# Decoder layer with paged attention, retention and mixture-of-experts feed-forward

A Trainium2 kernel in raw Bass, and a series of changes to it. Each change is traced through the code, then its result is given.

One kernel projects 256 prompt tokens and 32 sample tokens, runs paged and prompt attention and retention, then routes tokens through 32 experts in pairs. Each engine has its own program. The tensor engine fills two rings of PSUM banks, one emptied by the scalar engine (`a_full`, `a_empty`) and one by the vector engine (`d_full`, `d_empty`). Cache pages enter `kv[:, j, s, :]` in eight key steps and then eight value steps. In the key steps the sync queue brings sequences 0 to 2 of each group of four and counts on `kv_in[j]`, while the gpsimd queue brings sequence 3 and counts on `kv_pool_in[j]`; the sync queue brings all four value pages. A page buffer is reloaded only after `d_full` or `v_used` shows that the tensor engine has read it.

## The inputs

The reference program's inputs, by name, type and shape:

~~~text
x_prompt: float32 [1, 256, 1024]
x_sample: float32 [8, 4, 1024]
cache_k: float32 [1, 160, 128, 8, 64]
cache_v: float32 [1, 160, 128, 8, 64]
state_ret: float32 [1, 8, 4, 128, 128]
page_table: int32 [8, 16]
norm1_g: float32 [1, 1024]
w_in: float32 [1, 1024, 3584]
ret_norm_g: float32 [1, 512]
w_out: float32 [1, 1024, 1024]
norm2_g: float32 [1, 1024]
router_w: float32 [1, 1024, 32]
router_b: float32 [1, 32]
w_gate_up: float32 [1, 32, 1024, 2048]
b_gate_up: float32 [1, 32, 2048]
w_down: float32 [1, 32, 1024, 1024]
b_down: float32 [1, 32, 1024]
final_norm_g: float32 [1024]
~~~

## The kernel

This version passes the check below. Parts that the changes do not touch are left out, as marked.

~~~python
from contextlib import ExitStack
import numpy as np
import concourse.bass as bass
from concourse import mybir
F32 = mybir.dt.float32
I32 = mybir.dt.int32
U32 = mybir.dt.uint32
ALU = mybir.AluOpType
ACT = mybir.ActivationFunctionType
AXX = mybir.AxisListType.X
P = 128
D = 1024
KC = D // P
LP = 256
NS = 32
SEQS = 8
PAGES = 16
TILES = 3
TOK = LP + NS
COLS = (P, P, NS)
E = 32
F2 = 2048
SLOTS = 64
PAIRS = E // 2
ROUNDS = -(-TOK // SLOTS)
EXTRA = 18
BIG = 1.0e4
NEG = -1.0e30
EPS = 1e-5
RH = 4
MH = 8
SCALE = 64 ** -0.5
KSCALE = 128 ** -0.5
LIMIT = 7.0
ALPHA = 1.702
LOGITS = (4, 6, 4)
HEADS0 = (0, 2, 4, 6, 1, 3, 5, 7)
HEADS1 = (0, 2, 1, 3, 4, 6, 5, 7)
GAMMA = [1.0 - 2.0 ** (-5 - h) for h in range(RH)]
def shape_constants():
    parts = []
    def put(name, a):
        full = np.zeros((P, a.shape[1]), np.float32)
        full[: a.shape[0]] = a
        parts.append((name, full))
# ... lines 46 to 84 left out
    put("before8", np.tile(np.tril(np.ones((8, 8)), -1).reshape(1, 64), (P, 1)))
    put("valid", valid)
    first_late = sum(a.shape[1] for _, a in parts)
    put("iota", np.tile(np.arange(ROUNDS * SLOTS, dtype=np.float32), (P, 1)))
# ... lines 89 to 96 left out
    def __init__(self, banks, full, empty):
        self.banks, self.full, self.empty, self.n, self.base = banks, full, empty, 0, 0
    def bank(self):
        return self.banks[self.n % 2]
    def wait_empty(self, pe):
        if self.n >= 2:
            pe.wait_ge(self.empty, self.base + (self.n - 1))
    def filled(self, instruction):
        instruction.then_inc(self.full, 1)
        self.n += 1
        return self.n
    def wait_full(self, eng):
        eng.wait_ge(self.full, self.base + (self.n + 1))
    def emptied(self, instruction):
        instruction.then_inc(self.empty, 1)
        self.n += 1
        return self.n
    def loop(self, base):
        self.base = base
    def leave(self, passes, per_pass):
        self.base = 0
        self.n += (passes - 1) * per_pass
def build_kernel(nc, t, table, outs):
    with ExitStack() as ctx:
        def sem(name):
            return ctx.enter_context(nc.semaphore(name))
        ncols = table["late"][0]
        late_cols = sum(c for _, c in table.values()) - ncols
        WORDS = 53176
        arena = ctx.enter_context(nc.sbuf_tensor("arena", [P, WORDS], F32))
        psum = ctx.enter_context(nc.psum_tensor("psum", [P, 8, 512], F32))
        def at(start, *dims):
            flat = arena[:, start:start + int(np.prod(dims))]
            if len(dims) == 1:
                return flat
            names = "abcd"[:len(dims)]
            return flat.rearrange(f"p ({' '.join(names)}) -> p {' '.join(names)}",
                                  **dict(zip(names, dims)))
# ... lines 135 to 137 left out
        DN = 16384
# ... lines 139 to 152 left out
        def const(name):
            a, n = table[name]
            return consts[:, a:a + n]
# ... lines 156 to 165 left out
        KV = cur; cur += 8192
        kv = at(KV, 4, 4, 512)
        HT = cur; cur += 2304
        h_t = at(HT, KC, TOK)
        Z = cur; cur += 4608
        z = at(Z, 3, TILES, 512)
        mv_s = at(cur, 512); cur += 512
        SR = cur; cur += 4096
        s_raw = at(SR, 2, PAGES * P)
        Q = cur; cur += 3328
# ... lines 176 to 178 left out
        MX = cur; cur += 2304
# ... lines 180 to 195 left out
        f_gain = at(SR + 3072, D)
        h2_t = at(HT, KC, TOK)
        hn = at(Z, TILES, D)
        out2 = at(Z + 3072, D)
# ... lines 200 to 209 left out
        esel = at(KV + 5760, 2, SLOTS)
        bgu = at(KV + 5888, F2)
        assert KV + 5888 + F2 <= HT
        y_out = hn
        lg = at(Q, TILES, E)
# ... lines 215 to 232 left out
        late = at(Q + 3328 - late_cols, late_cols)
        assert Q + 3328 - late_cols >= Q + 2690
        def late_const(name):
            a, n = table[name]
            return late[:, a - ncols:a - ncols + n]
        iota, earlier, ones = late_const("iota"), late_const("earlier"), late_const("ones")
        rw = at(C0 + table["cos"][0], KC, E)
        rb = at(C0 + table["cos"][0] + KC * E, E)
        assert (KC + 1) * E <= table["cos"][1] + table["sin"][1]
        rankm = at(MX + 288, TILES, E + 2)
        gates = at(MX + 390, TILES, E + 2)
        x_p = t["x_prompt"][0].rearrange("(t p) d -> p t d", p=P)
        x_s = t["x_sample"].rearrange("s i d -> (s i) d")
        w_in = t["w_in"][0].rearrange("(k p) e -> p k e", p=P)
        w_out = t["w_out"][0].rearrange("(k p) e -> p k e", p=P)
        w_gu = t["w_gate_up"][0]
        w_dn = t["w_down"][0]
        ck = t["cache_k"][0].rearrange("n p h d -> n p (h d)")
        cv = t["cache_v"][0].rearrange("n p h d -> n p (h d)")
        n_phys = ck.shape[0]
        BLOCKS = [4, 5, 6, 0, 1, 2, 3]
        SLOT = [0, 1, 2, 0, 1, 2, 0]
        late_in, st2_stored = sem("late_in"), sem("st2_stored")
        consts_in, tables_in, gains_in, pages_in, router_in = map(sem, (
            "consts_in", "tables_in", "gains_in", "pages_in", "router_in"))
        x_in = [sem(f"x_in{i}") for i in range(TILES)]
        win_in = [sem(f"win_in{i}") for i in range(3)]
        kv_in = [sem(f"kv_in{i}") for i in range(4)]
        kv_pool_in = [sem(f"kv_pool_in{i}") for i in range(4)]
        state_in, y_in, fg_in, bias_in = map(sem, ("state_in", "y_in", "fg_in", "bias_in"))
        a_full, a_empty, d_full, d_empty = map(sem, ("a_full", "a_empty", "d_full", "d_empty"))
        act_step, dve_step, pool_step = map(sem, ("act_step", "dve_step", "pool_step"))
        zeroed = sem("zeroed")
        x_rms, x_rstd, x_scaled, qblk_ready = map(sem, ("x_rms", "x_rstd", "x_scaled", "qblk_ready"))
        own_full, own_ready = sem("own_full"), sem("own_ready")
        qk_done, s_evac = sem("qk_done"), sem("s_evac")
        soft_bias, probs_ready, own_probs = map(sem, ("soft_bias", "probs_ready", "own_probs"))
        v_used, o_norm = sem("v_used"), sem("o_norm")
# ... lines 271 to 275 left out
        sig_ready, var_ready, std_ready, ret_ready = map(sem, (
            "sig_ready", "var_ready", "std_ready", "ret_ready"))
        wo_full, y_zero, y_ready, y_std, y_rstd, hn_ready = map(sem, (
            "wo_full", "y_zero", "y_ready", "y_std", "y_rstd", "hn_ready"))
        lg_full, d4_ready, e4_ready, gates_ready, rank_full = map(sem, (
            "lg_full", "d4_ready", "e4_ready", "gates_ready", "rank_full"))
        gt_full, rank_ready, moe_zero = map(sem, ("gt_full", "rank_ready", "moe_zero"))
        over_ready, work_ready = sem("over_ready"), sem("work_ready")
        gu_in = [sem(f"gu_in{i}") for i in range(KC)]
        dn_in = [sem(f"dn_in{i}") for i in range(4)]
        gu_used, dn_used, u_read, esel_ready = map(sem, (
            "gu_used", "dn_used", "u_read", "esel_ready"))
        glu_ready, sigm_ready, a_ready, at_full, at_ready, out_ready = map(sem, (
            "glu_ready", "sigm_ready", "a_ready", "at_full", "at_ready", "out_ready"))
        comb_full, comb_added, sgt_full, sgt_ready = map(sem, (
            "comb_full", "comb_added", "sgt_full", "sgt_ready"))
        lin_ready, selg_eq, qdm_zero = sem("lin_ready"), sem("selg_eq"), sem("qdm_zero")
        sel_ready, selg_ready, xt_full, xt_ready = map(sem, (
            "sel_ready", "selg_ready", "xt_full", "xt_ready"))
        picked_ready = sem("picked_ready")
        sq_ready, f_rstd, yo_ready, stored = map(sem, ("sq_ready", "f_rstd", "yo_ready", "stored"))
        mark = {}
        block = ctx.enter_context(nc.Block())
        def wait_all(engine, marks):
            for semaphore, value in marks:
                engine.wait_ge(semaphore, value)
        def extra_pairs(engine):
            engine.wait_ge(over_ready, 1)
            return engine.value_load(n_over_i[0:1, 0:1], min_val=0, max_val=EXTRA)
        def load_pages(engine, seqs, done, cache, g, i, wait):
            pages = {}
            for s in seqs:
                row = page_sb[0:1, bass.ds(i * 4 + PAGES * (4 * g + s), 4)]
                pages[s] = nc.values_load_multi_w_load_instructions(
                    row, engines=[engine.engine], min_val=0, max_val=n_phys - 1)[1]
            for j in range(4):
                wait(j)
                for s in seqs:
                    engine.dma_start(kv[:, j, s, :], cache[bass.ds(pages[s][j], 1)].rearrange("a p n -> p (a n)"))\
                        .then_inc(done[j], 16)
        SP_SEQS, POOL_SEQS = (0, 1, 2), (3,)
        def k_pages(engine, seqs, done, g, i):
            load_pages(engine, seqs, done, ck, g, i, lambda j: engine.wait_ge(
                d_full, i * 8 + (mark["k_base"] + 32 * g + 2 * j - 6)))
        @block.tensor
        def _(pe):
            A = Ring((0, 1), a_full, a_empty)
            V = Ring((2, 3), d_full, d_empty)
            mm, tr = nc.tensor.matmul, nc.tensor.transpose
            def transposes(ring, blocks, rows=P):
                ring.wait_empty(pe)
                b = ring.bank()
                col = 0
                for src in blocks:
                    m = src.shape[1]
                    last = tr(psum[0:m, b, col:col + rows], src, ident[0:rows, 0:rows])
                    col += rows
                return ring.filled(last)
            def project(b):
# ... lines 335 to 338 left out
                for tile, ring in ((0, A), (1, V)):
                    ring.wait_empty(pe)
                    for k in range(KC):
                        last = mm(psum[:, ring.bank(), :], lhs[:, k, tile * P:(tile + 1) * P],
                                  w[:, k, :], start=k == 0, stop=k == KC - 1)
                    marks.append((ring, ring.filled(last)))
                ring = V if b % 2 else A
                ring.wait_empty(pe)
                for k in range(KC):
                    for j in range(4):
                        last = mm(psum[NS * j:NS * (j + 1), ring.bank(), 0:P],
                                  lhs[:, k, LP:TOK], w[:, k, j * P:(j + 1) * P],
                                  start=k == 0, stop=k == KC - 1)
                marks.append((ring, ring.filled(last)))
                mark[f"block{b}"] = (ring.full, ring.n)
                mark[f"z{b}"] = [(r.empty, n) for r, n in marks]
                return marks
            def evacuated(marks):
                for ring, n in marks:
                    pe.wait_ge(ring.empty, n)
            def z_transposes(slot, sample_ring, before=()):
                got = []
                for tile, ring in ((0, A), (1, V), (2, sample_ring)):
                    r = COLS[tile]
                    n = transposes(ring, [z[0:r, slot, tile, c * P:(c + 1) * P] for c in range(4)], r)
                    got.append((ring, n))
                return got
            pe.sem_inc(qk_done, 2)
# ... lines 367 to 389 left out
            for g in range(2):
                for c in range(4):
                    for s in range(4):
                        last = mm(psum[NS * s:NS * (s + 1), 5, NS * g:NS * (g + 1)],
                                  q_blk[:, 4 * g + s, c, :], mk_t[:, c, LP:TOK],
                                  start=c == 0, stop=c == 3)
            last.then_inc(own_full, 1)
            mark["k_base"] = V.n
            for g in range(2):
                a0, v0 = A.n, V.n
                with pe.Fori(0, 4) as i:
                    A.loop(i * 8)
                    V.loop(i * 8)
                    def scores(j):
                        pe.wait_ge(a_empty, i * 8 + (a0 + 2 * j + 2))
                        pe.wait_ge(d_empty, i * 8 + (v0 + 2 * j + 2))
                        if j == 0:
                            pe.wait_ge(s_evac, i + (4 * g + 1))
                        for c in range(4):
                            for s in range(4):
                                last = mm(psum[NS * s:NS * (s + 1), 4, P * j:P * (j + 1)],
                                          q_blk[:, 4 * g + s, c, :], kt_sb[:, j % 2, s, c, :],
                                          start=c == 0, stop=c == 3)
                        last.then_inc(qk_done, 1)
                    for j in range(4):
                        pe.wait_ge(kv_in[j], i * 48 + 48 * (4 * g + 1))
                        pe.wait_ge(kv_pool_in[j], i * 16 + 16 * (4 * g + 1))
                        for s in range(4):
                            transposes(A if s < 2 else V,
                                       [kv[:, j, s, c * P:(c + 1) * P] for c in range(4)])
                        if j:
                            scores(j - 1)
                    scores(3)
                A.leave(4, 8)
                V.leave(4, 8)
            def p_transposes(v):
                g, q = v // 4, v % 4
                pe.wait_ge(probs_ready, g + 1)
                n = transposes(A, [s_raw[:, g, (4 * q + j) * P:(4 * q + j + 1) * P] for j in range(4)])
                mark[f"pt{v}"] = (a_full, n)
                return n
            def own_transposes(g):
                pe.wait_ge(own_probs, g + 1)
                V.wait_empty(pe)
                return V.filled(tr(psum[0:NS, V.bank(), 0:P], own_s[:, g, :], ident))
            def values(v, n_pt, n_own=None):
                g, q = v // 4, v % 4
                pe.wait_ge(a_empty, n_pt)
                if q == 0:
                    pe.wait_ge(d_empty, n_own)
                    pe.wait_ge(mvs_ready, 1)
                    for s in range(4):
                        mm(psum[NS * s:NS * (s + 1), 6 + g, :], pt_own[0:NS, g, NS * s:NS * (s + 1)],
                           mv_s[0:NS, :], start=True, stop=False, skip_group_check=True)
                for j in range(4):
                    pe.wait_ge(kv_in[j], 48 * 8 + 64 * (v + 1))
                    for s in range(4):
                        last = mm(psum[NS * s:NS * (s + 1), 6 + g, :],
                                  pt_sb[:, v % 2, j * P + NS * s:j * P + NS * (s + 1)],
                                  kv[:, j, s, :], start=False, stop=q == 3 and j == 3,
                                  skip_group_check=True)
                    last.then_inc(v_used, 1)
            def o_transposes(g):
                pe.wait_ge(o_norm, g + 1)
                n = transposes(V, [o_sb[g][:, c * P:(c + 1) * P] for c in range(4)])
                mark[f"o_t{g}"] = (d_full, n)
            project(3)
            pt = p_transposes(0)
            po = own_transposes(0)
            for u in range(6):
                V.wait_empty(pe)
                heads = HEADS0[4 * u:4 * u + 4] if u < 2 else HEADS1[2 * (u - 2):2 * (u - 2) + 2]
                for n, h in enumerate(heads):
                    r = 64 * (h % 2)
                    tile, w = (0, P) if u < 2 else (1, LP)
                    last = mm(psum[:, V.bank(), n * w:(n + 1) * w],
                              mq_t[r:r + 64, h // 2, tile * P:(tile + 1) * P],
# ... lines 467 to 474 left out
            for u in range(6):
                n = transposes(V if u % 2 else A, [s_prompt[:, 4 * u + j, :] for j in range(4)])
            values(2, pt)
            pe.wait_ge(a_empty, A.n)
            pe.wait_ge(d_empty, V.n)
            evacuated(mv)
            for half, ring in ((0, A), (1, V)):
                ring.wait_empty(pe)
                b = ring.bank()
                for c in range(2):
                    for u in range(2):
# ... lines 486 to 490 left out
                        mm(o[:, P:LP], z[:, 2, 0, 64 * h:64 * (h + 1)], pt_prompt[:, n1, :],
                           start=True, stop=False)
                        last = mm(o[:, P:LP], z[:, 2, 1, 64 * h:64 * (h + 1)],
                                  pt_prompt[:, n1 + 1, :], start=False, stop=True)
# ... lines 495 to 538 left out
            def output_part(tile, half, bank, chunks):
                for k in chunks:
                    last = mm(psum[:, bank, :], mix_t[:, k, tile * P:(tile + 1) * P],
                              win[:, (7 + half) % 3, k, :], start=k == 4, stop=k == 3,
                              skip_group_check=True)
                return last
# ... lines 545 to 568 left out
            pe.wait_ge(d_empty, sc[2])
            pe.wait_ge(state_in, 16)
            retention_output(2)
            def sample_state(h):
# ... lines 573 to 607 left out
            def logits(tile):
                w = COLS[tile]
                for k in range(KC):
                    last = mm(psum[0:w, LOGITS[tile], E * tile:E * (tile + 1)], h2_t[:, k, tile * P:tile * P + w],
                              rw[:, k, :], start=k == 0, stop=k == KC - 1)
                return last
            def norm_transposes(tile):
                for ring, k0 in ((A, 0), (V, 4)):
                    transposes(ring, [hn[:, tile, k * P:(k + 1) * P] for k in range(k0, k0 + 4)])
# ... lines 617 to 643 left out
            for tile in range(4):
                parts = [(ones, n) for n in range(min(tile, 3))]
                parts += [(earlier, tile)] if tile < 3 else []
                for n, (lhs, src) in enumerate(parts):
                    last = mm(psum[:, 5, E * tile:E * (tile + 1)], lhs, picked[:, src, :],
                              start=n == 0, stop=n == len(parts) - 1)
            last.then_inc(rank_full, 1)
# ... lines 651 to 670 left out
            def pair(n, ahead):
                pe.wait_ge(xt_ready, n + (1 if ahead else 2))
                pe.wait_ge(esel_ready, n + (1 if ahead else 2))
                for e in range(2):
                    pe.wait_ge(u_read, n * 2 + (e + 1))
                    lhs = slice(SLOTS * e, SLOTS * (e + 1))
                    for b in range(2):
                        for g in range(2):
                            c = 1024 * g + 512 * b
                            mm(psum[64 * g:64 * (g + 1), b, :], esel[:, e, :], bgu[:, c:c + 512],
                               start=True, stop=False, skip_group_check=True)
                    for k in range(KC):
                        pe.wait_ge(gu_in[k], n * 32 + 16 * (e + 1))
                        for b in range(2):
                            for g in range(2):
                                c = 1024 * g + 512 * b
                                last = mm(psum[64 * g:64 * (g + 1), b, :], xt[:, k, lhs],
                                          gu[:, k, c:c + 512], start=False, stop=k == KC - 1,
                                          skip_group_check=True)
                        last.then_inc(gu_used, 1)
                    if e == 0:
                        combine(n)
                        pe.wait_ge(selg_ready, n + 1)
                        for tile in range(3):
                            last = tr(psum[:, 7, P * tile:P * (tile + 1)],
                                      selg[:, tile].rearrange("p a b -> p (a b)"), ident)
                        last.then_inc(sgt_full, 1)
# ... lines 698 to 721 left out
            for tile in range(3):
                last = tr(psum[0:E, 2, P * tile:P * (tile + 1)], gates[:, tile, 0:E], ident)
            last.then_inc(gt_full, 1)
            pe.wait_ge(bias_in, 32)
            pe.sem_inc(out_ready, 1)
            pe.sem_inc(sgt_full, 1)
            with pe.Fori(0, PAIRS) as n:
                pair(n, True)
            more = extra_pairs(pe)
            with pe.If(more > 0):
                with pe.Fori(PAIRS, more + PAIRS) as n:
                    pe.wait_ge(sgt_ready, n + 1)
                    gather(n + 1)
                    pair(n, False)
            with pe.Else():
                pe.nop()
            combine(more + PAIRS)
        @block.scalar
        def _(act):
            A = Ring((0, 1), a_full, a_empty)
            chain = [0]
            def link(ins):
                chain[0] += 1
                ins.then_inc(act_step, 1)
                act.wait_ge(act_step, chain[0])
            def copy(out, in_, scale=1.0):
                return nc.scalar.activation(out, in_, ACT.Copy, scale=scale)
            def evacuate(out, rows=P, width=512):
                A.wait_full(act)
                A.emptied(copy(out, psum[0:rows, A.bank(), 0:width]))
            def evacuate_sample(out):
                A.wait_full(act)
                for j in range(4):
                    ins = copy(out[:, P * j:P * (j + 1)], psum[NS * j:NS * (j + 1), A.bank(), 0:P])
                A.emptied(ins)
            def evacuate_scaled(dst, w, tile, chunks, gains):
                A.wait_full(act)
                for n, k in enumerate(chunks):
                    ins = copy(dst[:, k, tile * P:tile * P + w],
                               psum[:, A.bank(), n * w:(n + 1) * w], scale=gains[:, k:k + 1])
                A.emptied(ins)
            def evacuate_t(dst, tile):
                w = COLS[tile]
                A.wait_full(act)
                A.emptied(copy(dst[:, 0:4, tile * P:tile * P + w],
                               psum[:, A.bank(), 0:4 * w].rearrange("p (c w) -> p c w", c=4)))
            act.wait_ge(zeroed, 1)
            act.wait_ge(consts_in, 16)
            def square(tile):
                r = COLS[tile]
                act.wait_ge(x_in[tile], 16)
                link(nc.scalar.activation(at(MX, D)[0:r], x_sb[0:r, tile, :], ACT.Square,
                                          accum_out=stat[0:r, tile:tile + 1]))
            def square_root(tiles):
                nc.scalar.activation(stat[:, 3 + tiles.start:3 + tiles.stop], stat[:, tiles], ACT.Sqrt,
                                     scale=1.0 / D, bias=const("eps")).then_inc(x_rms, 1)
# ... lines 778 to 790 left out
            def evacuate_block(slot):
                A.wait_full(act)
                A.emptied(copy(z[:, slot, 0, :], psum[:, A.bank(), :], scale=stat[:, 6:7]))
# ... lines 794 to 801 left out
            for g in range(2):
                with act.Fori(0, 4) as i:
                    A.loop(i * 8)
                    for j in range(4):
# ... lines 806 to 809 left out
                    act.wait_ge(qk_done, i * 4 + (16 * g + 4 + 2))
                    copy(s_raw[:, g, bass.ds(i * 512, 512)], psum[:, 4, :]).then_inc(s_evac, 1)
                A.leave(4, 8)
            def probabilities(g):
                act.wait_ge(soft_bias, g + 1)
                for b in range(8):
                    s = s_raw[:, g, 256 * b:256 * (b + 1)]
                    ins = nc.scalar.activation(s, s, ACT.Exp, bias=sm[:, g, 24 + b:25 + b],
                                               scale=SCALE, accum_out=sm[:, g, 40 + b:41 + b])
                ins.then_inc(probs_ready, 1)
                nc.scalar.activation(own_s[:, g, :], own_s[:, g, :], ACT.Exp,
                                     bias=sm[:, g, 32:33], scale=SCALE,
                                     accum_out=sm[:, g, 48:49]).then_inc(own_probs, 1)
            def evacuate_pt(v):
                if v >= 2:
                    act.wait_ge(v_used, 4 * (v - 1))
                evacuate(pt_sb[:, v % 2, :])
            probabilities(0)
            evacuate_block(0)
            evacuate_pt(0)
# ... lines 830 to 837 left out
                                           accum_out=pm[:, 40 + h:41 + h])
            ins.then_inc(p_exp, 1)
            evacuate_pt(1)
            act.wait_ge(mk_stored, 32)
            evacuate_block(1)
            evacuate_sample(z[0:NS, 1, 2, :])
            evacuate_pt(2)
            for u in range(0, 6, 2):
                evacuate(pt_prompt[:, 4 * u:4 * u + 4, :].rearrange("p b t -> p (b t)"))
            probabilities(1)
            A.wait_full(act)
            A.emptied(copy(mix_t[:, 4:6, 0:LP], psum[:, A.bank(), :].rearrange("p (c w) -> p c w", c=2)))
            evacuate_pt(3)
            act.wait_ge(mv_stored, 32)
            act.wait_ge(mvs_ready, 1)
            evacuate_block(2)
            evacuate_pt(4)
            act.wait_ge(rot_done, 1)
            evacuate_block(0)
# ... lines 857 to 865 left out
            def evacuate_retention(tile):
                evacuate(ret_o[0:COLS[tile], tile].rearrange("p h d -> p (h d)"), rows=COLS[tile])
# ... lines 868 to 880 left out
            def root(n, tile):
                act.wait_ge(y_ready, n + 1)
                link(nc.scalar.activation(x_nat, y[:, tile, :], ACT.Square,
                                          accum_out=stat[:, 9 + tile:10 + tile]))
                nc.scalar.activation(stat[:, 12 + tile:13 + tile], stat[:, 9 + tile:10 + tile], ACT.Sqrt,
                                     scale=1.0 / D, bias=const("eps")).then_inc(y_std, 1)
            def scaled(n, tile):
                act.wait_ge(y_rstd, n + 1)
                copy(hn[:, tile, :], y[:, tile, :], scale=stat[:, 15 + tile:16 + tile])\
                    .then_inc(hn_ready, 1)
# ... lines 891 to 904 left out
            def gathered(n):
                act.wait_ge(xt_full, n + 1)
                for k in range(KC):
                    ins = copy(xt[:, k, :], psum[:, 6 + k // 4, P * (k % 4):P * (k % 4 + 1)],
                               scale=gain[:, 8 + k:9 + k])
                ins.then_inc(xt_ready, 1)
# ... lines 911 to 943 left out
        def _(dve):
            V = Ring((2, 3), d_full, d_empty)
            v = nc.vector
            chain = [0]
            def link(ins):
                chain[0] += 1
                ins.then_inc(dve_step, 1)
                dve.wait_ge(dve_step, chain[0])
            def evacuate(out, rows=P, width=512):
                V.wait_full(dve)
                V.emptied(v.tensor_copy(out, psum[0:rows, V.bank(), 0:width]))
            def evacuate_sample(out):
                V.wait_full(dve)
                for j in range(4):
                    ins = v.tensor_copy(out[:, P * j:P * (j + 1)], psum[NS * j:NS * (j + 1), V.bank(), 0:P])
                V.emptied(ins)
            def evacuate_scaled(dst, w, tile, chunks, gains):
                V.wait_full(dve)
                for n, k in enumerate(chunks):
                    ins = v.tensor_scalar(dst[:, k, tile * P:tile * P + w],
                                          psum[:, V.bank(), n * w:(n + 1) * w],
                                          gains[:, k:k + 1], None, ALU.mult)
                V.emptied(ins)
            def evacuate_t(dst, tile):
                w = COLS[tile]
                V.wait_full(dve)
                V.emptied(v.tensor_copy(dst[:, 0:4, tile * P:tile * P + w],
                                        psum[:, V.bank(), 0:4 * w].rearrange("p (c w) -> p c w", c=4)))
# ... lines 972 to 981 left out
            def evacuate_block(slot):
                V.wait_full(dve)
                V.emptied(v.tensor_scalar(z[:, slot, 1, :], psum[:, V.bank(), :], stat[:, 7:8], None,
                                          ALU.mult))
# ... lines 986 to 1005 left out
            def choose(g):
# ... lines 1007 to 1025 left out
                link(v.tensor_scalar(w[:, 32:33], w[:, 33:34], -SCALE, None, ALU.mult))
                v.tensor_scalar(bias, bias, w[:, 32:33], None, ALU.add).then_inc(soft_bias, 1)
            def normalise(g):
                dve.wait_ge(own_probs, g + 1)
                w = sm[:, g, :]
                link(v.reduce_sum(w[:, 49:50], w[:, 40:49], axis=AXX))
                link(v.reciprocal(w[:, 50:51], w[:, 49:50]))
                dve.wait_ge(v_used, 16 * (g + 1))
                v.tensor_scalar(o_sb[g], psum[:, 6 + g, :], w[:, 50:51], None, ALU.mult).then_inc(o_norm, 1)
            def heads_to_mix(g):
                V.wait_full(dve)
# ... lines 1037 to 1043 left out
            def evacuate_own(g):
                evacuate(pt_own[0:NS, g, :], rows=NS, width=P)
# ... lines 1046 to 1066 left out
            link(v.reduce_max(pm[:, 8:16], s_prompt[:, 8:24, :].rearrange("p (h b) t -> p h (b t)", h=8), axis=AXX))
            v.tensor_scalar(pm[:, 16:32], pm[:, 0:16], -SCALE, None, ALU.mult).then_inc(p_bias, 1)
            dve.wait_ge(mk_stored, 32)
            evacuate_block(1)
# ... lines 1071 to 1114 left out
            def new_states(h):
                for half in range(2):
                    V.wait_full(dve)
                    s = state[:, 4 * half:4 * half + 4, h, :]
                    V.emptied(v.scalar_tensor_tensor(
                        s, s, GAMMA[h] ** 4, psum[:, V.bank(), :].rearrange("p (s d) -> p s d", s=4),
                        ALU.mult, ALU.add))
            dve.wait_ge(state_in, 16)
            new_states(0)
            new_states(1)
# ... lines 1125 to 1151 left out
            def inverse(n, tile):
                dve.wait_ge(y_std, n + 1)
                v.reciprocal(stat[:, 15 + tile:16 + tile], stat[:, 12 + tile:13 + tile]).then_inc(y_rstd, 1)
# ... lines 1155 to 1187 left out
            for tile in (0, 2, 1):
                w = COLS[tile]
                dve.wait_ge(lg_full, 2 if tile == 1 else 1)
                link(v.tensor_tensor(lg[0:w, tile, :], psum[0:w, LOGITS[tile], E * tile:E * (tile + 1)], rb[0:w, :],
                                     ALU.add))
# ... lines 1193 to 1224 left out
            link(v.reduce_sum(gates[:, :, 0:E], hotw.rearrange("p t k e -> p t e k"), axis=AXX))
            v.tensor_tensor(gates[:, :, 0:E], gates[:, :, 0:E], valid, ALU.mult).then_inc(gates_ready, 1)
            tot = psum[:, 5, 3 * E:4 * E].rearrange("p (n e) -> p n e", e=2)
            link(v.reduce_max(pair_n, tot, axis=AXX))
# ... lines 1229 to 1233 left out
            def choose_bias(first):
                v.tensor_copy(esel, ident[:, bass.ds(first, 2)].unsqueeze(2).broadcast_to([P, 2, SLOTS]))\
                    .then_inc(esel_ready, 1)
            def pair(n, ahead):
                for e in range(2):
# ... lines 1239 to 1241 left out
                    two = lambda w: w.rearrange("p (b f) -> p b f", b=2)
                    v.tensor_scalar(two(g_sb), u[:, :, :, 0], LIMIT, None, ALU.min).then_inc(glu_ready, 1)
                    v.tensor_scalar(two(l_sb), u[:, :, :, 1], LIMIT, -LIMIT, ALU.min, ALU.max)\
                        .then_inc(u_read, 1)
# ... lines 1246 to 1273 left out
            with dve.If(more > 0):
# ... lines 1275 to 1296 left out
                dve.wait_ge(work_ready, 1)
                with dve.Fori(PAIRS, more + PAIRS) as n:
                    first = dve.value_load(work_i[0:1, 0, bass.ds(n - PAIRS, 1)], min_val=0, max_val=E - 2)
                    row = dve.value_load(work_i[0:1, 1, bass.ds(n - PAIRS, 1)], min_val=SLOTS,
                                         max_val=(ROUNDS - 1) * SLOTS)
                    slots = iota[:, bass.ds(row, SLOTS)]
                    dve.wait_ge(xt_full, n + 1)
                    one_hot(n + 1, slots, first, False)
                    dve.wait_ge(sgt_full, n + 1)
                    one_hot(n, slots, first, True)
                    choose_bias(first)
                    pair(n, False)
            with dve.Else():
                dve.nop()
            def final_norm(tile):
# ... lines 1312 to 1325 left out
        def _(pool):
            g_ = nc.gpsimd
            chain = [0]
            def link(ins):
                chain[0] += 1
                ins.then_inc(pool_step, 1)
                pool.wait_ge(pool_step, chain[0])
            link(g_.memset(stat, 0.0))
            pool.sem_inc(zeroed, 1)
            link(g_.memset(z.rearrange("p a b c -> p (a b c)"), 0.0))
            pool.sem_inc(zeroed, 1)
            link(g_.memset(q_blk.rearrange("p a b c -> p (a b c)"), 0.0))
            pool.wait_ge(pages_in, 16)
            load_pages(pool, POOL_SEQS, kv_pool_in, ck, 0, 0, lambda j: None)
            wait_all(pool, mark["mq_t"])
            for c in range(4):
                for u in range(2):
                    h = 2 * c + u
                    ins = g_.tensor_copy(q_blk[64 * u:64 * (u + 1), :, c, 4 * h:4 * h + 4],
                                         mq_t[64 * u:64 * (u + 1), c, LP:TOK].rearrange("p (s i) -> p s i", s=SEQS))
            ins.then_inc(qblk_ready, 1)
            def store(prompt, sampled, slot, done):
                pool.dma_start(prompt[0, 0].rearrange("(t p) h d -> p t (h d)", p=P),
                               z[:, slot, 0:2, :]).then_inc(done, 16)
                pool.dma_start(sampled[0].rearrange("s i h d -> (s i) (h d)"),
                               z[0:NS, slot, 2, :]).then_inc(done, 16)
            wait_all(pool, mark["z1"])
            store(outs[2], outs[5], 1, mk_stored)
            wait_all(pool, mark["z2"])
            g_.tensor_copy(mv_s[0:NS, :], z[0:NS, 2, 2, :]).then_inc(mvs_ready, 1)
            store(outs[3], outs[6], 2, mv_stored)
            for i in range(1, 4):
                k_pages(pool, POOL_SEQS, kv_pool_in, 0, i)
            with pool.Fori(0, 4) as i:
                k_pages(pool, POOL_SEQS, kv_pool_in, 1, i)
            cos, sin = (const(n).rearrange("p (t f) -> p t f", t=TILES).unsqueeze(2)
                        .broadcast_to([P, TILES, RH, 64]) for n in ("cos", "sin"))
            pool.wait_ge(tables_in, 16)
            wait_all(pool, mark["prompt_o"])
            t1, t2 = tmp[:, :, :, 0:64], tmp[:, :, :, 64:128]
            for slot, dst, waits in ((0, rot_q, mark["z3"]), (1, rot_k, mark["z4"])):
                wait_all(pool, waits)
                src = z[:, slot].rearrange("p t (h d) -> p t h d", h=RH)
                x1, x2 = src[:, :, :, 0:64], src[:, :, :, 64:128]
                o1, o2 = dst[:, :, :, 0:64], dst[:, :, :, 64:128]
                g_.tensor_tensor(t1, x2, sin, ALU.mult)
# ... lines 1372 to 1398 left out
            pool.dma_start(outs[7][0].rearrange("s h k v -> k (s h) v"),
                           state.rearrange("p s h v -> p (s h) v")).then_inc(state_stored, 16)
            pool.wait_ge(*mark["pt7"])
            link(g_.memset(y[:, 2, :], 0.0))
# ... lines 1403 to 1409 left out
            pool.wait_ge(*mark["w_out"])
            g_.memset(rankm.rearrange("p a b -> p (a b)"), BIG)
            link(g_.memset(gates.rearrange("p a b -> p (a b)"), 0.0))
            pool.sem_inc(moe_zero, 1)
        @block.sync
        def _(sp):
# ... lines 1416 to 1420 left out
            sp.dma_start(gain_in[8:16, :], t["norm2_g"][0].rearrange("(k p) -> k p", p=P)).then_inc(gains_in, 16)
            sp.dma_start(gain_in[16:20, :], t["ret_norm_g"][0].rearrange("(k p) -> k p", p=P)).then_inc(gains_in, 16)
            sp.dma_start(x_sb[:, 1, :], x_p[:, 1, :]).then_inc(x_in[1], 16)
            def load_block(b):
                if b >= 3:
                    sp.wait_ge(*mark[f"block{b - 3}"])
                src = w_in[:, :, 512 * BLOCKS[b]:512 * (BLOCKS[b] + 1)] if b < 7 else \
                    w_out[:, :, 512 * (b - 7):512 * (b - 6)]
                sp.dma_start(win[:, b % 3], src).then_inc(win_in[b % 3], 16)
            load_block(0)
            sp.dma_start(page_sb[:, :], t["page_table"].rearrange("(a s) n -> a (s n)", a=1)).then_inc(pages_in, 16)
            load_block(1)
            sp.dma_start(consts[:, head:], t["shape_consts"][:, head:ncols]).then_inc(tables_in, 16)
            sp.wait_ge(pages_in, 16)
            load_pages(sp, SP_SEQS, kv_in, ck, 0, 0, lambda j: None)
            load_block(2)
            load_block(3)
            load_block(4)
            k_pages(sp, SP_SEQS, kv_in, 0, 1)
            load_block(5)
            k_pages(sp, SP_SEQS, kv_in, 0, 2)
            k_pages(sp, SP_SEQS, kv_in, 0, 3)
            with sp.Fori(0, 4) as i:
                k_pages(sp, SP_SEQS, kv_in, 1, i)
            for v in range(8):
                def wait(j, v=v):
                    if v == 0:
                        sp.wait_ge(d_full, mark["k_base"] + 64 + 2 * j - 6)
                    else:
                        sp.wait_ge(v_used, 4 * (v - 1) + j + 1)
                load_pages(sp, range(4), kv_in, cv, v // 4, v % 4, wait)
                if v == 0:
                    sp.dma_start(state.rearrange("p s h v -> p (s h) v"),
                                 t["state_ret"][0].rearrange("s h k v -> k (s h) v")).then_inc(state_in, 16)
                    load_block(6)
                if v == 2:
                    load_block(7)
                if v == 4:
                    load_block(8)
            def load_gu(e, k):
                src = w_gu[e] if isinstance(e, int) else w_gu[bass.ds(e, 1)].rearrange("a d f -> (a d) f")
                sp.dma_start(gu[:, k, :], src[P * k:P * (k + 1), :]).then_inc(gu_in[k], 16)
            def load_dn(e, q):
                src = w_dn[e] if isinstance(e, int) else w_dn[bass.ds(e, 1)].rearrange("a d f -> (a d) f")
                sp.dma_start(dn[:, 2 * q:2 * q + 2, :],
                             src[2 * P * q:2 * P * (q + 1), :].rearrange("(m p) n -> p m n", p=P))\
                    .then_inc(dn_in[q], 16)
            sp.wait_ge(*mark["block6"])
            load_gu(0, 0)
            load_gu(0, 1)
            sp.wait_ge(rot_done, 2)
            sp.dma_start(rw, t["router_w"][0].rearrange("(k p) e -> p k e", p=P)).then_inc(router_in, 16)
# ... lines 1473 to 1484 left out
            sp.wait_ge(state_stored, 16)
            load_gu(0, 6)
            load_gu(0, 7)
            sp.wait_ge(ret_ready, 1)
            for q in range(4):
                load_dn(0, q)
            sp.wait_ge(*mark["w_out"])
            for k in range(2, 6):
                load_gu(0, k)
            def load_expert(e, n, one):
                for k in range(KC):
                    sp.wait_ge(gu_used, n * 16 + (8 * one + k - 7))
                    load_gu(e, k)
                for q in range(4):
                    sp.wait_ge(dn_used, n * 8 + (4 * one + q - 3))
                    load_dn(e, q)
            load_expert(1, 0, 1)
            with sp.Fori(1, PAIRS) as n:
                for one in range(2):
                    load_expert(n * 2 + one, n, one)
            more = extra_pairs(sp)
            with sp.If(more > 0):
                sp.wait_ge(work_ready, 1)
                with sp.Fori(PAIRS, more + PAIRS) as n:
                    first = sp.value_load(work_i[0:1, 0, bass.ds(n - PAIRS, 1)], min_val=0, max_val=E - 2)
                    for one in range(2):
                        load_expert(first + one, n, one)
# ... lines 1512 to 1524 left out
_INS = ["x_prompt", "x_sample", "cache_k", "cache_v", "state_ret", "page_table", "norm1_g", "w_in",
        "ret_norm_g", "w_out", "norm2_g", "router_w", "router_b", "w_gate_up", "b_gate_up",
        "w_down", "b_down", "final_norm_g"]
_OUTS = [(1, 256, 1024), (8, 4, 1024), (1, 1, 256, 8, 64), (1, 1, 256, 8, 64), (1, 1, 4, 128, 128),
         (1, 8, 4, 8, 64), (1, 8, 4, 8, 64), (1, 8, 4, 128, 128)]
def kernel(**inputs):
# ... lines 1531 to 1535 left out
    tensors = {name: nc.dram_tensor(name, a.shape, mybir.dt.from_np(a.dtype), kind="ExternalInput").ap()
               for name, a in arrays.items()}
    outs = [nc.dram_tensor(f"out_{i}", shape, F32, kind="ExternalOutput").ap()
# ... lines 1539 to 1543 left out
~~~

## The check

Each version is built for the chip and then run in the instruction-level simulator with its race detector on. The run must end, and the outputs must be finite and agree with the reference within bounds. A version can fail by a data race (a PSUM bank conflict among them), a semaphore race, a deadlock, NaN or inf, wrong values, a read of memory that it has not written, or a refusal by the build. The simulator fills memory that was never written with NaN and refuses most reads of bytes that still belong to an earlier tile.

## Change 1, to the kernel above

~~~diff
--- before.py
+++ after.py
@@ -302,21 +302,6 @@
         def extra_pairs(engine):
             engine.wait_ge(over_ready, 1)
             return engine.value_load(n_over_i[0:1, 0:1], min_val=0, max_val=EXTRA)
-        def load_pages(engine, seqs, done, cache, g, i, wait):
-            pages = {}
-            for s in seqs:
-                row = page_sb[0:1, bass.ds(i * 4 + PAGES * (4 * g + s), 4)]
-                pages[s] = nc.values_load_multi_w_load_instructions(
-                    row, engines=[engine.engine], min_val=0, max_val=n_phys - 1)[1]
-            for j in range(4):
-                wait(j)
-                for s in seqs:
-                    engine.dma_start(kv[:, j, s, :], cache[bass.ds(pages[s][j], 1)].rearrange("a p n -> p (a n)"))\
-                        .then_inc(done[j], 16)
-        SP_SEQS, POOL_SEQS = (0, 1, 2), (3,)
-        def k_pages(engine, seqs, done, g, i):
-            load_pages(engine, seqs, done, ck, g, i, lambda j: engine.wait_ge(
-                d_full, i * 8 + (mark["k_base"] + 32 * g + 2 * j - 6)))
         @block.tensor
         def _(pe):
             A = Ring((0, 1), a_full, a_empty)
@@ -412,8 +397,7 @@
                                           start=c == 0, stop=c == 3)
                         last.then_inc(qk_done, 1)
                     for j in range(4):
-                        pe.wait_ge(kv_in[j], i * 48 + 48 * (4 * g + 1))
-                        pe.wait_ge(kv_pool_in[j], i * 16 + 16 * (4 * g + 1))
+                        pe.wait_ge(kv_in[j], i * 64 + 64 * (4 * g + 1))
                         for s in range(4):
                             transposes(A if s < 2 else V,
                                        [kv[:, j, s, c * P:(c + 1) * P] for c in range(4)])
@@ -442,7 +426,7 @@
                         mm(psum[NS * s:NS * (s + 1), 6 + g, :], pt_own[0:NS, g, NS * s:NS * (s + 1)],
                            mv_s[0:NS, :], start=True, stop=False, skip_group_check=True)
                 for j in range(4):
-                    pe.wait_ge(kv_in[j], 48 * 8 + 64 * (v + 1))
+                    pe.wait_ge(kv_in[j], 64 * (8 + v + 1))
                     for s in range(4):
                         last = mm(psum[NS * s:NS * (s + 1), 6 + g, :],
                                   pt_sb[:, v % 2, j * P + NS * s:j * P + NS * (s + 1)],
@@ -1335,8 +1319,6 @@
             link(g_.memset(z.rearrange("p a b c -> p (a b c)"), 0.0))
             pool.sem_inc(zeroed, 1)
             link(g_.memset(q_blk.rearrange("p a b c -> p (a b c)"), 0.0))
-            pool.wait_ge(pages_in, 16)
-            load_pages(pool, POOL_SEQS, kv_pool_in, ck, 0, 0, lambda j: None)
             wait_all(pool, mark["mq_t"])
             for c in range(4):
                 for u in range(2):
@@ -1354,10 +1336,6 @@
             wait_all(pool, mark["z2"])
             g_.tensor_copy(mv_s[0:NS, :], z[0:NS, 2, 2, :]).then_inc(mvs_ready, 1)
             store(outs[3], outs[6], 2, mv_stored)
-            for i in range(1, 4):
-                k_pages(pool, POOL_SEQS, kv_pool_in, 0, i)
-            with pool.Fori(0, 4) as i:
-                k_pages(pool, POOL_SEQS, kv_pool_in, 1, i)
             cos, sin = (const(n).rearrange("p (t f) -> p t f", t=TILES).unsqueeze(2)
                         .broadcast_to([P, TILES, RH, 64]) for n in ("cos", "sin"))
             pool.wait_ge(tables_in, 16)
@@ -1427,28 +1405,42 @@
                 src = w_in[:, :, 512 * BLOCKS[b]:512 * (BLOCKS[b] + 1)] if b < 7 else \
                     w_out[:, :, 512 * (b - 7):512 * (b - 6)]
                 sp.dma_start(win[:, b % 3], src).then_inc(win_in[b % 3], 16)
+            def load_pages(cache, g, i, wait):
+                pages = []
+                for s in range(4):
+                    row = page_sb[0:1, bass.ds(i * 4 + PAGES * (4 * g + s), 4)]
+                    pages.append(nc.values_load_multi_w_load_instructions(
+                        row, engines=[sp.engine], min_val=0, max_val=n_phys - 1)[1])
+                for j in range(4):
+                    wait(j)
+                    for s in range(4):
+                        sp.dma_start(kv[:, j, s, :], cache[bass.ds(pages[s][j], 1)].rearrange("a p n -> p (a n)"))\
+                            .then_inc(kv_in[j], 16)
+            def k_pages(g, i):
+                load_pages(ck, g, i, lambda j: sp.wait_ge(
+                    d_full, i * 8 + (mark["k_base"] + 32 * g + 2 * j - 6)))
             load_block(0)
             sp.dma_start(page_sb[:, :], t["page_table"].rearrange("(a s) n -> a (s n)", a=1)).then_inc(pages_in, 16)
             load_block(1)
             sp.dma_start(consts[:, head:], t["shape_consts"][:, head:ncols]).then_inc(tables_in, 16)
             sp.wait_ge(pages_in, 16)
-            load_pages(sp, SP_SEQS, kv_in, ck, 0, 0, lambda j: None)
+            load_pages(ck, 0, 0, lambda j: None)
             load_block(2)
             load_block(3)
             load_block(4)
-            k_pages(sp, SP_SEQS, kv_in, 0, 1)
+            k_pages(0, 1)
             load_block(5)
-            k_pages(sp, SP_SEQS, kv_in, 0, 2)
-            k_pages(sp, SP_SEQS, kv_in, 0, 3)
+            k_pages(0, 2)
+            k_pages(0, 3)
             with sp.Fori(0, 4) as i:
-                k_pages(sp, SP_SEQS, kv_in, 1, i)
+                k_pages(1, i)
             for v in range(8):
                 def wait(j, v=v):
                     if v == 0:
                         sp.wait_ge(d_full, mark["k_base"] + 64 + 2 * j - 6)
                     else:
                         sp.wait_ge(v_used, 4 * (v - 1) + j + 1)
-                load_pages(sp, range(4), kv_in, cv, v // 4, v % 4, wait)
+                load_pages(cv, v // 4, v % 4, wait)
                 if v == 0:
                     sp.dma_start(state.rearrange("p s h v -> p (s h) v"),
                                  t["state_ret"][0].rearrange("s h k v -> k (s h) v")).then_inc(state_in, 16)
~~~

The change moves the key-page loads for sequence 3 from the gpsimd queue to the sync queue, so all page loads count on `kv_in`, and rescales the tensor engine's waits. Two things are to be checked: whether every `kv_in[j]` threshold equals the increments issued through the pages about to be read, and whether the sync queue's page loads and `load_block` calls, in their order, never wait on work that needs a later one.

The new `load_pages` runs `for s in range(4)`, so each call adds 4 × 16 = 64 to every `kv_in[j]`. Key step (g, i) ends at 64 × (4g + i + 1), which is `i * 64 + 64 * (4 * g + 1)`. Eight key steps give 512, and value step `v` ends at `64 * (8 + v + 1)`. The next load into `kv[:, j]` waits for `d_full` or `v_used`, both raised by the tensor engine after its `kv_in[j]` wait. So each threshold equals everything issued by then.

In `k_pages(0, 1)` the wait is `k_base` + 8 + 2j - 6, that is `k_base` + 2j + 2: the count once page j of step 0 has made its two fills of the V ring. Those pages were issued by the earlier `load_pages(ck, 0, 0, ...)`. Every later page load also waits on the step before it.

The `load_block` calls keep their places and their wait on `block{b - 3}`. The tensor engine already needed sequences 0 to 2 out of these same calls, so adding sequence 3 makes no step need a later call. The gpsimd queue gains no wait.

Verdict: it passes the check.

Result: the version passed the check.

## Change 2, on top of change 1

This one passes the check and is taken as given; a later change starts from it.

~~~diff
--- before.py
+++ after.py
@@ -258,7 +258,6 @@
         x_in = [sem(f"x_in{i}") for i in range(TILES)]
         win_in = [sem(f"win_in{i}") for i in range(3)]
         kv_in = [sem(f"kv_in{i}") for i in range(4)]
-        kv_pool_in = [sem(f"kv_pool_in{i}") for i in range(4)]
         state_in, y_in, fg_in, bias_in = map(sem, ("state_in", "y_in", "fg_in", "bias_in"))
         a_full, a_empty, d_full, d_empty = map(sem, ("a_full", "a_empty", "d_full", "d_empty"))
         act_step, dve_step, pool_step = map(sem, ("act_step", "dve_step", "pool_step"))
~~~

## Change 3, on top of change 2

~~~diff
--- before.py
+++ after.py
@@ -425,7 +425,7 @@
                         mm(psum[NS * s:NS * (s + 1), 6 + g, :], pt_own[0:NS, g, NS * s:NS * (s + 1)],
                            mv_s[0:NS, :], start=True, stop=False, skip_group_check=True)
                 for j in range(4):
-                    pe.wait_ge(kv_in[j], 64 * (8 + v + 1))
+                    pe.wait_ge(kv_in[j], 48 * 8 + 64 * (v + 1))
                     for s in range(4):
                         last = mm(psum[NS * s:NS * (s + 1), 6 + g, :],
                                   pt_sb[:, v % 2, j * P + NS * s:j * P + NS * (s + 1)],
~~~

The change replaces the threshold of the `kv_in[j]` wait in `values`, `64 * (8 + v + 1)`, with `48 * 8 + 64 * (v + 1)`. Two things are to be checked: whether `kv_in[j]` can reach the new threshold only after all four value pages of step `v` have landed in `kv[:, j]`, and whether the `v_used` increments that release `kv[:, j]` for reloading still follow reads of the intended pages.

In the version it starts from, every page load is on the sync queue and each call of `load_pages` adds 4 × 16 = 64 to `kv_in[j]`. Eight key steps leave it at 512; the last key step itself waits for 64 × 3 + 64 × 5 = 512. For `v` = 0 the new threshold is 48 × 8 + 64 = 448, which the key pages alone have already passed. The four value pages of step 0 finish only at 576. In general the threshold equals 64 × (6 + v + 1), two whole steps short.

The first read, `kv[:, 0, 0, :]` in `values(0, ...)`, is thus ordered only after the last key page. The value DMA into the same bytes is issued on the sync queue after `d_full` and may still be writing. The matmul can take key data or a partly written page: a data race on `kv`, harmful on a chip too.

Each `v_used` increment follows those unordered matmuls. It therefore releases `kv[:, j]` for step 1 without showing that step 0's pages had landed. That fault is met later than the first read.

Verdict: it fails with a data race.

Result: the version failed with a data race.

~~~text
RaceCondition: Single-core race (core 0)
READ(arena) without proper synchronization with prior op WRITE(arena) that updates kv_in0 to 528, but this READ only waited on kv_in0 >= 512. The prior op is SDMA packets on HWDGE queue of SP (qSPDynamicHW) engines 0,1,2,3,4,5,6,7,8,9,10,11,12,13,14,15 (#143 on engine 0).
Prior Instruction I-4894 :  SP DMACopy out=[dt.float32@arena_set+26744:[[53176, 128], [1, 512]], R64[SP_bcreg0_lo:SP_bcreg0_hi]] in=[dt.float32@cache_v_set:R[SP_tmp_4892][[512, 128], [1, 512]], R64[SP_bcreg0_lo:SP_bcreg0_hi]] queue=qSPDynamicHW mode=Copy oob_is_err=True cce_op=AluOpType.bypass single_packet=False ant_dge_precooked=True  update:S[kv_in0]+=16
[cut]
~~~

## Change 4, to the kernel above

~~~diff
--- before.py
+++ after.py
@@ -1335,8 +1335,6 @@
             link(g_.memset(z.rearrange("p a b c -> p (a b c)"), 0.0))
             pool.sem_inc(zeroed, 1)
             link(g_.memset(q_blk.rearrange("p a b c -> p (a b c)"), 0.0))
-            pool.wait_ge(pages_in, 16)
-            load_pages(pool, POOL_SEQS, kv_pool_in, ck, 0, 0, lambda j: None)
             wait_all(pool, mark["mq_t"])
             for c in range(4):
                 for u in range(2):
~~~

The change removes the gpsimd queue's wait on `pages_in` and its first `load_pages` call, which fetched the first four key pages of sequence 3. Two things are to be checked: whether `kv_pool_in[j]` still reaches each threshold the tensor engine waits for, with the matching page in `kv[:, j, 3, :]`, and whether the gpsimd queue's remaining reads of `page_sb` are ordered after its load.

The tensor engine's first key step, g = 0 and i = 0, waits on `kv_in[0]` for 48 and then on `kv_pool_in[0]` for 16. The sync queue's first `load_pages` supplies the 48. Only gpsimd loads count on `kv_pool_in`, and the first one left is `k_pages(pool, POOL_SEQS, kv_pool_in, 0, i)` with i = 1. For page 0 it waits on `d_full` for 8 + `k_base` - 6, that is `k_base` + 2. `mark["k_base"]` is `V.n` just before the key loop, so the two missing fills are the transposes of sequences 2 and 3 of page 0. They stand behind the `kv_pool_in[0]` wait.

So the tensor engine waits for gpsimd with `kv_pool_in[0]` at 0, and gpsimd waits for the tensor engine with `d_full` at `k_base`. The sync queue's own `k_pages` call for step 1 needs the same `k_base` + 2. This is a deadlock.

The other place holds: the next gpsimd read of `page_sb` follows `wait_all(pool, mark["z2"])`, the evacuation of block 2. `load_block(2)` issues that block's weights after `sp.wait_ge(pages_in, 16)`.

Verdict: it deadlocks.

Result: the version deadlocked.

~~~text
DeadlockException: Deadlock detected!
simulate(): machine quiescent with 7 timeline(s) still parked — deadlock:
  Core 0: PE waits for PL, PL waits for PE.
  The program has branches, so an instruction said to be still to come may never run.
  Core 0: PE is stuck at I-7117 (FusedRegOps, just before kernel.py:331): kv_pool_in0 (Sem117) is 0 and must be >= 16. PL I-3512 (DMACopy, kernel.py:314) would add 16, but comes 1 instruction after I-7175, where PL is stuck; 3 more instructions would add to it.
  Core 0: PL is stuck at I-7175 (FusedRegOps, just before kernel.py:314): d_full (Sem127) is 10 and must be >= 12. PE I-354 (Matmult, kernel.py:331) would add 1, but comes 14 instructions after I-7117, where PE is stuck; 54 more instructions would add to it.
[cut]
~~~
